# A change to a kernel

A Trainium2 kernel in Tile for eight cores. Each change is traced through the code before it is run; then its result is given, and at the end why.

## The inputs

From the reference program:

~~~python
D_MODEL = 2048
BATCH = 1
SEQ = 256
DEPTH = 1
CHUNK = 64
EPS = 1e-6
A_WIDTH = D_MODEL
A_GROUPS = 8
A_GROUP_W = A_WIDTH // A_GROUPS
A_BLOCK = 128
B_HEAD_DIM = 128
B_HEADS = D_MODEL // B_HEAD_DIM
KV_LATENT = D_MODEL // 4
IDX_HEADS = D_MODEL // 128
IDX_DIM = 64
TOPK_MAX = 256
Q_BLOCK = 128
D_FF = ((8 * D_MODEL + 3 * 256 - 1) // (3 * 256)) * 256
SPLIT_SIZES = (2 * A_WIDTH, B_HEADS * B_HEAD_DIM, KV_LATENT, IDX_HEADS * IDX_DIM, IDX_DIM, IDX_HEADS, 2 * D_MODEL)
N_IN = 2 * A_WIDTH + B_HEADS * B_HEAD_DIM + KV_LATENT + IDX_HEADS * IDX_DIM + IDX_DIM + IDX_HEADS + 2 * D_MODEL
kernel_name = "hybrid_gmlp_dsa_block"
_first_inputs = setup_float32
_narrow_inputs = setup_float32
~~~

The reference program's inputs, by name, type and shape, before any split over the cores:

~~~text
x: bfloat16 [1, 256, 2048]
norm1_g: bfloat16 [1, 2048]
w_in: bfloat16 [1, 2048, 11856]
a_ln_g: bfloat16 [1, 2048]
a_ln_b: bfloat16 [1, 2048]
a_w_s: bfloat16 [1, 8, 128, 128]
a_b_s: bfloat16 [1, 8, 128]
kv_norm_g: bfloat16 [1, 512]
w_uk: bfloat16 [1, 512, 16, 128]
w_uv: bfloat16 [1, 512, 16, 128]
w_oa: bfloat16 [1, 2048, 2048]
w_ob: bfloat16 [1, 2048, 2048]
w_out: bfloat16 [1, 2048, 2048]
norm2_g: bfloat16 [1, 2048]
w_ff_gate: bfloat16 [1, 2048, 5632]
w_ff_up: bfloat16 [1, 2048, 5632]
w_ff_down: bfloat16 [1, 5632, 2048]
final_g: bfloat16 [2048]
~~~

## The kernel

This version passes the check below. Lines that stand in the diff are not repeated here, as marked.

~~~python
import numpy as np
import concourse.bass as bass
import concourse.tile as tile
from concourse import mybir
BF = mybir.dt.bfloat16
F32 = mybir.dt.float32
ACT = mybir.ActivationFunctionType
ALU = mybir.AluOpType
AX = mybir.AxisListType
PEE = mybir.EngineType.PE
PLE = mybir.EngineType.Pool
SPE = mybir.EngineType.SP
C8 = ("core_a", "core_b", "hbm")
NEG = -1.0e30
GONE = -3.0e38
G = [list(range(8))]
EPS = 1e-6
def input_shard_spec():
    return {
        "a_ln_g": (None, C8),
        "a_ln_b": (None, C8),
        "a_w_s": (None, C8, None, None),
        "a_b_s": (None, C8, None),
        "w_uk": (None, None, C8, None),
        "w_uv": (None, None, C8, None),
        "w_oa": (None, None, C8),
        "w_ob": (None, None, C8),
        "w_out": (None, None, C8),
        "norm2_g": (None, C8),
        "w_ff_gate": (None, None, C8),
        "w_ff_up": (None, None, C8),
        "w_ff_down": (None, None, C8),
        "final_g": (C8,),
    }
def _tables():
    t = np.zeros((128, 128 + 32 + 64), np.float32)
    t[:, :128] = np.eye(128)
    for p in range(128):
        t[p, 128 + p % 32] = 1.0
        for rt in range(4):
            half, h2 = rt // 2, rt % 2
            t[p, 160 + rt * 16 + 2 * (4 * half + p // 32) + h2] = 1.0
    rep = np.zeros((32, 128), np.float32)
    for p in range(32):
        for r in range(4):
            rep[p, r * 32 + p] = 1.0
    adm = np.zeros((8, 32, 256), np.float32)
    key = np.arange(256) // 64
    for c in range(8):
        for i in range(32):
            pos = (i // 16) * 128 + c * 16 + i % 16
            adm[c, i] = np.where(key <= pos // 64, 0.0, NEG)
    return t, rep, adm
def kernel(tc, ins, outs):
    nc = tc.nc
    import ml_dtypes
    t_np, rep_np, adm_np = _tables()
    t_d = nc.inline_tensor(t_np, name="tbl")
    id_d = nc.inline_tensor(np.eye(128).astype(ml_dtypes.bfloat16), name="idt")
    rep_d = nc.inline_tensor(rep_np, name="rept")
    adm_d = nc.inline_tensor(adm_np, name="admt")
    with (
        tc.sbuf_pool(name="const", bufs=1) as cp,
        tc.sbuf_pool(name="wts", bufs=1) as wp,
        tc.sbuf_pool(name="acts", bufs=1) as ap,
        tc.sbuf_pool(name="tmp", bufs=2) as tp,
        tc.psum_pool(name="ps", bufs=1) as pp,
    ):
        ea = ap.tile([128, 2, 2048], BF, name="ea")
        eb = ap.tile([128, 2, 8, 256], BF, name="eb")
        ec = ap.tile([128, 2, 8, 256], BF, name="ec")
        ed = ap.tile([128, 2, 8, 256], BF, name="ed")
        qi = cp.tile([128, 8, 32], F32, name="qi")
        kT = cp.tile([128, 8, 32], F32, name="kT")
        cT = cp.tile([128, 8, 128], BF, name="cT")
        vsa = cp.tile([128, 8, 2, 6], F32, name="vsa")
        bias = cp.tile([128, 2, 256], BF, name="bias")
        hst = cp.tile([128, 8, 2], F32, name="hst")
# ... lines 79 to 85 stand in the diff
    ea, eb, ec, ed, qi, kT, cT, vsa, bias, hst, s_all = shared
    x = ins["x"]
    wv = ins["w_in"][0].rearrange("(k p) n -> p k n", p=128)
    SYNC = mybir.DependencyInfo(mybir.DependencyClass.Sync, mybir.DependencyReason.DATA)
    sems = list(cc.sems)
    def exch(dst, src, pat, kind="repeat", **kw):
        sem = sems.pop(0)
        kw[kind] = pat
        inc = cc.remote_dma_broadcast_einops(dst, src, remote_sem=sem, **kw)
        cc.wait_inc(sem, inc, acquire=[dst])
# ... lines 96 to 107 stand in the diff
    for c in (0, 1):
        SY.dma_start(out=xn[:, :, c * 512 : (c + 1) * 512], in_=xr[:, :, c * 512 : (c + 1) * 512])
    S.dma_start(out=identb[:], in_=id_d[:, :])
# ... lines 111 to 116 stand in the diff
    w_qi = wp.tile([128, 16, 128], BF, name="w_qi", tag="t4", bufs=2)
    w_ck = wp.tile([128, 16, 128], BF, name="w_ck", tag="t4", bufs=2)
    def halves(t, src, n=2):
        w = 16 // n
        for i in range(n):
            ld(t[:, i * w : (i + 1) * w, :], src[:, i * w : (i + 1) * w])
    halves(w_qi, wv[:, :, bass.ds(pid * 128 + 6656, 128)])
    ld(w_kw[:], wv[:, :, slice(7680, 7760)])
    def big(name):
        return wp.tile([128, 16, 256], BF, name=name, tag="wbig", bufs=5)
    def wbig(name, off):
        t = big(name)
        halves(t, wv[:, :, bass.ds(pid * 256 + off, 256)])
        return t
    def wsq(name, key):
        t = big(name)
        halves(t, ins[key][0].rearrange("(k p) n -> p k n", p=128))
        return t
    w_v = wbig("w_v", 2048)
    tbl = cp.tile([128, 224], F32, name="tbl_s")
    SY.dma_start(out=tbl[:], in_=t_d[:, :])
    halves(w_ck, wv[:, :, bass.ds((pid // 2) * 128 + 6144, 128)])
    rep = cp.tile([32, 128], F32, name="rep_s")
    SY.dma_start(out=rep[:], in_=rep_d[:, :])
    adm = cp.tile([32, 256], F32, name="adm_s")
    SY.dma_start(out=adm[:], in_=adm_d[bass.ds(pid, 1), :, :].rearrange("a p k -> (a p) k"))
    w_q = wbig("w_q", 4096)
    small = cp.tile([8, 128], BF, name="small")
    SY.dma_start(out=small[0:4, :], in_=ins["kv_norm_g"][0].rearrange("(a p) -> a p", p=128))
    SY.dma_start(out=small[4:6, :], in_=ins["norm2_g"][0].rearrange("(a p) -> a p", p=128))
    wsn = cp.tile([128, 128], BF, name="wsn")
    SY.dma_start(out=wsn[:], in_=ins["a_w_s"][0, 0])
    lng = cp.tile([128, 256], BF, name="lng")
    SY.dma_start(out=lng[:], in_=ins["a_ln_g"][0:1, :].to_broadcast([128, 256]))
    lnb = cp.tile([128, 256], BF, name="lnb")
    SY.dma_start(out=lnb[:], in_=ins["a_ln_b"][0:1, :].to_broadcast([128, 256]))
    bs = cp.tile([128, 128], BF, name="bs")
    SY.dma_start(out=bs[:], in_=ins["a_b_s"][0, 0:1, :].to_broadcast([128, 128]))
    w_u = wbig("w_u", 0)
    w_uk = wp.tile([128, 4, 2, 128], BF, name="w_uk")
    ld(w_uk[:], ins["w_uk"][0].rearrange("(k p) h d -> p k h d", p=128))
    w_uv = wp.tile([128, 4, 256], BF, name="w_uv")
    ld(w_uv[:], ins["w_uv"][0].rearrange("(k p) h d -> p k (h d)", p=128))
    w_ga = wbig("w_ga", 7760)
    w_gb = wbig("w_gb", 9808)
    w_oa = wsq("w_oa_s", "w_oa")
    w_ob = wsq("w_ob_s", "w_ob")
    xo = cp.tile([128, 2, 256], BF, name="xo")
    SY.dma_start(out=xo[:], in_=xr[:, :, bass.ds(pid * 256, 256)])
# ... lines 166 to 173 stand in the diff
    ld(w_gu[:, :, 0:64], gv[:, :, 640:704])
    ld(w_gu[:, :, 64:128], uv_[:, :, 640:704])
    wdn = ins["w_ff_down"][0].rearrange("(r f) n -> r f n", r=8)
    w_d = []
    for j in range(5):
        if j % 2 == 0:
            w_dt = wp.tile([128, 2, 8, 256], BF, name=f"w_d{j}", tag="wbig", bufs=5)
        w_d.append(w_dt[:, j % 2])
        ld(w_d[j], wdn[:, j * 128 : (j + 1) * 128, :].rearrange("r p n -> p r n"))
    w_dr = w_dt[0:64, 1]
    ld(w_dr, wdn[:, 640:704, :].rearrange("r p n -> p r n"))
    fg = cp.tile([128, 256], BF, name="fg")
    SY.dma_start(out=fg[:], in_=ins["final_g"][:].unsqueeze(0).to_broadcast([128, 256]))
# ... lines 187 to 194 stand in the diff
    V.memset(onesb[:], 1.0)
    mhalf = cp.tile([128, 4], F32, name="mhalf")
    V.memset(mhalf[:], -0.5)
    def acc(shape, name):
        return pp.tile(shape, F32, name=name, tag="acc", bufs=4)
    def ptr(shape, name, dt=BF):
        return pp.tile(shape, dt, name=name, tag="tr", bufs=2)
    def psm(shape, name, dt=F32):
        return pp.tile(shape, dt, name=name, tag="sm", bufs=2)
    def t1k(shape, name, dt=F32):
        return tp.tile(shape, dt, name=name, tag="t1k", bufs=6)
    def rsqrt(dst, src, scale):
        n = src.shape[-1]
        t = tp.tile([src.shape[0], n], F32, name="rs_t")
        V.tensor_scalar(out=t[:], in0=src, scalar1=scale, scalar2=EPS, op0=ALU.mult, op1=ALU.add)
        GP.tensor_tensor(out=dst, in0=t[:], in1=mhalf[0 : src.shape[0], 0:n], op=ALU.pow)
    def bcast(nat, name, n=2):
        d = t1k([128, n, 128], "bc_d")
        for a in range(n):
            V.tensor_scalar(out=d[:, a, :], in0=identf, scalar1=nat[:, a : a + 1], scalar2=None, op0=ALU.mult)
        ps = psm([128, n, 128], "bc_ps")
        PE.matmul(ps[:].rearrange("p a t -> p (a t)"), onesf[:], d[:].rearrange("p a t -> p (a t)"), start=True, stop=True)
        r = cp.tile([128, n, 128], F32, name=name)
# ... lines 218 to 224 stand in the diff
    g1f = cp.tile([128, 16], F32, name="g1f")
    V.tensor_copy(out=g1f[:], in_=pg1[:])
    xh = ap.tile([128, 16, 256], BF, name="xh")
    xl = eb[:].rearrange("p a r t -> p (a r) t")
    pq = acc([128, 256], "pq")
    pqv = pq[:].rearrange("p (s a t) -> p s a t", s=8, a=2)
# ... lines 231 to 237 stand in the diff
                PE.transpose(pt[:, k2, tt * 128 : (tt + 1) * 128], xn[:, tt, k * 128 : (k + 1) * 128], identb[:])
# ... lines 239 to 265 stand in the diff
        for k in range(16):
            PE.matmul(pw[:], src[:, k, :], w_kw[:, k, 64:80], start=(i == 0 and k == 0), stop=(i == 1 and k == 15))
    wix = cp.tile([32, 16], F32, name="wix")
    V.tensor_copy(out=wix[:], in_=pw[:])
    junk = tp.tile([128, 256], BF, name="junk", bufs=1)
    ss = cp.tile([128, 2], F32, name="ss")
    for tt in range(2):
        S.activation(out=ed[:, 0].rearrange("p r t -> p (r t)"), in_=xn[:, tt, :], func=ACT.Square, accum_out=ss[:, tt : tt + 1])
    rsx = cp.tile([128, 2], F32, name="rsx")
# ... lines 275 to 305 stand in the diff
        in0=kT[:].rearrange("p r (a t) -> p r a t", a=2),
# ... lines 307 to 416 stand in the diff
        if n == 0:
            pgt[i] = acc([128, 2, 256], "pg")
        w = (w_ga, w_gb)[i]
        for k in range(16):
            PE.matmul(pgt[i][:, n, :], w[:, k, n * 128 : (n + 1) * 128], xh[:, k, :], start=(k == 0), stop=(k == 15))
        gs = t1k([128, 256], "gs")
        V.tensor_tensor(out=gs[:], in0=pgt[i][:, n, :], in1=rxf, op=ALU.mult)
# ... lines 424 to 432 stand in the diff
        pat = acc([128, 2, 256], "pat")
        for h in range(2):
            PE.matmul(pat[:, h, 0:nk], qT[:, h, tt * 128 : (tt + 1) * 128], khT[:, h, 0:nk], start=True, stop=False)
            PE.matmul(pat[:, h, 0:nk], identb[:], bias[:, tt, 0:nk], start=False, stop=True)
# ... lines 437 to 447 stand in the diff
            pb = tp.tile([128, 256], BF, name="pb", bufs=4)
            V.tensor_scalar(out=pb[:, 0:nk], in0=pe_[:, h, 0:nk], scalar1=ri[:, h : h + 1], scalar2=None, op0=ALU.mult)
            pbs[tt, h] = pb
    def attend(tt):
        yb_own = tp.tile([128, 2, 128], BF, name="yb_own")
        pT = ptr([128, 2, 2, 128], "pT")
        for h in range(2):
            for a in range(tt + 1):
                PE.transpose(pT[:, h, a, :], pbs[tt, h][:, a * 128 : (a + 1) * 128], identb[:])
        pTs = tp.tile([128, 2, 2, 128], BF, name="pTs")
        V.tensor_copy(out=pTs[:, :, 0 : tt + 1, :], in_=pT[:, :, 0 : tt + 1, :])
        py = psm([128, 2, 128], "py")
        for h in range(2):
            for a in range(tt + 1):
# ... lines 462 to 471 stand in the diff
    for o in range(2):
        for k in range(16):
            PE.matmul(pa[:, o, :], w_oa[:, k, o * 128 : (o + 1) * 128], yav[:, k // 2, k % 2, :], start=(k == 0), stop=(k == 15))
        V.tensor_tensor(out=av[:, o, :], in0=pa[:, o, :], in1=gt[0][:, o, :], op=ALU.mult)
    for tt in range(2):
        ts = slice(tt * 128, (tt + 1) * 128)
        yv = eb[:, tt].rearrange("p r (n t) -> p r n t", n=2)
        pb_ = acc([128, 2, 128], "pb_")
        for o in range(2):
            for k in range(16):
                PE.matmul(pb_[:, o, :], w_ob[:, k, o * 128 : (o + 1) * 128], yv[:, k // 2, k % 2, :], start=(k == 0), stop=(k == 15))
        bm = t1k([128, 2, 128], "bm")
        V.tensor_tensor(out=bm[:], in0=pb_[:], in1=gt[1][:, :, ts], op=ALU.mult)
        m_own = tp.tile([128, 2, 128], BF, name="m_own")
        V.tensor_tensor(out=m_own[:], in0=bm[:], in1=av[:, :, ts], op=ALU.add)
        gather(ec[:, tt], m_own[:].rearrange("p n t -> p (n t)"))
    hnat, hTs = [], []
    hst_own = cp.tile([128, 2], F32, name="hst_own")
    for tt in range(2):
        ts = slice(tt * 128, (tt + 1) * 128)
        mv_ = ec[:, tt].rearrange("p r (n t) -> p r n t", n=2)
        ph = acc([128, 2, 128], "ph")
        for o in range(2):
            for k in range(16):
                PE.matmul(ph[:, o, :], w_out[:, k, o * 128 : (o + 1) * 128], mv_[:, k // 2, k % 2, :], start=(k == 0), stop=(k == 15))
        hT = cp.tile([128, 2, 128], F32, name=f"hT{tt}")
        V.tensor_tensor(out=hT[:], in0=ph[:], in1=xoT[:, :, ts], op=ALU.add)
        hg_own = tp.tile([128, 2, 128], BF, name="hg_own")
        for n in range(2):
            S.activation(out=hg_own[:, n, :], in_=hT[:, n, :], func=ACT.Copy, scale=kvg[:, 4 + n : 5 + n])
        gather(ed[:, tt], hg_own[:].rearrange("p n t -> p (n t)"))
        hTs.append(hT)
    for tt in range(2):
        phn = psm([128, 256], "phn")
        for n in range(2):
            PE.transpose(phn[:, n * 128 : (n + 1) * 128], hTs[tt][:, n, :], identf)
        hn_ = cp.tile([128, 256], F32, name=f"hn{tt}")
        V.tensor_copy(out=hn_[:], in_=phn[:])
        hnat.append(hn_)
        S.activation(out=junk[:], in_=hn_[:], func=ACT.Square, accum_out=hst_own[:, tt : tt + 1])
    gather(hst[:], hst_own[:])
    hss = cp.tile([128, 2], F32, name="hss")
    V.tensor_reduce(out=hss[:], in_=hst[:].rearrange("p r a -> p a r"), axis=AX.X, op=ALU.add)
    rsh = cp.tile([128, 2], F32, name="rsh")
    rsqrt(rsh[:], hss[:], 1.0 / 2048)
    fbuf = [ea[:, 0], ea[:, 1], eb[:, 0], eb[:, 1], ec[:, 0], ec[:, 1]]
    fbuf = [f.rearrange("p (r t) -> p r t", r=8) if i < 2 else f for i, f in enumerate(fbuf)]
    hv = ed[:].rearrange("p a r (n t) -> p a (r n) t", n=2)
    rhf = None
    for j in range(6):
        f_own = tp.tile([128, 256], BF, name="f_own")
        pgu = acc([128, 2, 256], "pgu")
        if j == 0:
            for tt in range(2):
                for i, w in enumerate((w_g, w_up)):
                    for k in range(16):
                        PE.matmul(pgu[:, i, tt * 128 : (tt + 1) * 128], w[:, k, 0:128], hv[:, tt, k, :], start=(k == 0), stop=(k == 15))
            rhf = bcast(rsh, "rhb")[:].rearrange("p a t -> p (a t)")
        elif j < 5:
            for i, w in enumerate((w_g, w_up)):
                for k in range(16):
                    PE.matmul(pgu[:, i, :].rearrange("p (a t) -> p a t", a=2), w[:, k, j * 128 : (j + 1) * 128], hv[:, :, k, :], start=(k == 0), stop=(k == 15))
        else:
            for k in range(16):
                PE.matmul(pgu[:, 0, :].rearrange("p (a t) -> p a t", a=2), w_gu[:, k, :], hv[:, :, k, :], start=(k == 0), stop=(k == 15))
        gu = t1k([128, 2, 256], "gu") if False else tp.tile([128, 2, 256], F32, name="gu")
        sg = tp.tile([128, 256], F32, name="sg")
        if j < 5:
            V.tensor_tensor(out=gu[:], in0=pgu[:], in1=rhf.unsqueeze(1).to_broadcast([128, 2, 256]), op=ALU.mult)
            S.activation(out=sg[:], in_=gu[:, 0, :], func=ACT.Silu)
            V.tensor_tensor(out=f_own[:], in0=sg[:], in1=gu[:, 1, :], op=ALU.mult)
        else:
            V.memset(f_own[64:128, :], 0.0)
            V.tensor_tensor(out=gu[0:64, 0, :], in0=pgu[0:64, 0, :], in1=rhf[0:64, :], op=ALU.mult)
            V.tensor_tensor(out=gu[0:64, 1, :], in0=pgu[64:128, 0, :], in1=rhf[64:128, :], op=ALU.mult)
            S.activation(out=sg[0:64, :], in_=gu[0:64, 0, :], func=ACT.Silu)
            V.tensor_tensor(out=f_own[0:64, :], in0=sg[0:64, :], in1=gu[0:64, 1, :], op=ALU.mult)
        gather(fbuf[j], f_own[:])
    for tt in range(2):
        pd = acc([128, 256], "pd")
        for j in range(6):
            for r in range(8):
                n = 128 if j < 5 else 64
                PE.matmul(pd[:], fbuf[j][0:n, r, tt * 128 : (tt + 1) * 128], w_d[j][:, r, :] if j < 5 else w_dr[:, r, :], start=(j == 0 and r == 0), stop=(j == 5 and r == 7))
        h2 = t1k([128, 256], "h2")
        V.tensor_tensor(out=h2[:], in0=pd[:], in1=hnat[tt][:], op=ALU.add)
        s_own = tp.tile([128, 1], F32, name="s_own")
        S.activation(out=junk[:], in_=h2[:], func=ACT.Square, accum_out=s_own[:])
        o_own = tp.tile([128, 256], BF, name="o_own")
        V.tensor_tensor(out=o_own[:], in0=h2[:], in1=fg[:], op=ALU.mult)
        gather(s_all[:, tt, :].unsqueeze(2), s_own[:])
        gather(ed[:, tt], o_own[:])
    for tt in range(2):
        so = tp.tile([128, 1], F32, name="so")
        V.tensor_reduce(out=so[:], in_=s_all[:, tt, :], axis=AX.X, op=ALU.add)
        rf = tp.tile([128, 1], F32, name="rf")
        rsqrt(rf[:], so[:], 1.0 / 2048)
        res = xh[:].rearrange("p (a k) t -> p a (k t)", a=2)[:, tt, :]
        V.tensor_scalar(out=res, in0=ed[:, tt].rearrange("p r t -> p (r t)"), scalar1=rf[:], scalar2=None, op0=ALU.mult)
        S.dma_start(out=out[0, tt * 128 : (tt + 1) * 128, :], in_=res)
~~~

## The check

Each version is built for the chip and then run in the instruction-level simulator with its race detector on. The run must end, and the outputs must be finite and agree with the reference within bounds. A version can fail by a data race, a semaphore race, a deadlock, NaN or inf, wrong values, a read of memory that it has not written, or a refusal by the build. The simulator fills memory that was never written with NaN and refuses most reads of bytes that still belong to an earlier tile. Tile gives a tile its slot at its first write; tiles of one tag take their slots in the order in which the code first writes them, while other ready work may be reordered; a deadlock over slots is found when the kernel is built. The race detector takes semaphore waits and drains, with what follows from them, as order. Queue order serves between TensorE's matmuls and transposes, except in the row-tile case below; on another engine it does not order a compute instruction's write after an earlier compute instruction's read, whatever the distance. It also counts as data races, when nothing orders them, two engines on one PSUM bank and 32-partition quadrant, reads included; two matmuls from different row tiles of one tiling mode into one bank and quadrant; and two Pool instructions in which different Q7 cores both read or both write the same 16 partitions, the cores being counted from each operand's start partition. A wait on an engine's compute instruction covers its earlier compute instructions. Most reads of SBUF or PSUM bytes last written under another tensor's name are refused, padding included.

## Change 1, to the kernel above

~~~diff
--- before.py
+++ after.py
@@ -79,7 +79,7 @@
         s_all = cp.tile([128, 2, 8], F32, name="s_all")
         shared = [ea, eb, ec, ed, qi, kT, cT, vsa, bias, hst, s_all]
         with tc.collective(replica_groups=G, shared_outs=[t[:] for t in shared], sems=24) as cc:
-            with tc.manual_schedule(engines={PEE, PLE, SPE}):
+            with tc.manual_schedule(engines={PEE, PLE, SPE, mybir.EngineType.DVE, mybir.EngineType.Activation}):
                 _body(tc, nc, ins, outs[0], cc, cp, wp, ap, tp, pp, shared, t_d, id_d, rep_d, adm_d)
 def _body(tc, nc, ins, out, cc, cp, wp, ap, tp, pp, shared, t_d, id_d, rep_d, adm_d):
     V, S, PE, GP, SY = nc.vector, nc.scalar, nc.tensor, nc.gpsimd, nc.sync
@@ -96,12 +96,15 @@
     def gather(dst, src):
         exch(dst, src, "R p t -> S p R t")
     paced = []
+    SCALE = 128.0 ** -0.5
     def ld(out, in_):
         d = SY.dma_start(out=out, in_=in_)
         if len(paced) >= 3:
             tc.add_manual_dep(d.ins, paced[-3].ins.name, SYNC, reason="pace")
         paced.append(d)
-    xn = ea
+    w_g = wp.tile([128, 16, 640], BF, name="w_g")
+    w_up = wp.tile([128, 16, 640], BF, name="w_up")
+    xn = w_up[:].rearrange("p k n -> p (k n)")[:, 0:4096].rearrange("p (a d) -> p a d", a=2)
     xr = x[0].rearrange("(a p) d -> p a d", p=128)
     identb = cp.tile([128, 128], BF, name="identb")
     g1n = cp.tile([16, 128], BF, name="g1n")
@@ -111,6 +114,11 @@
     S.dma_start(out=g1n[:], in_=ins["norm1_g"][0].rearrange("(k p) -> k p", p=128))
     for c in (2, 3):
         S.dma_start(out=xn[:, :, c * 512 : (c + 1) * 512], in_=xr[:, :, c * 512 : (c + 1) * 512])
+    zeros = w_g[:].rearrange("p k n -> p (k n)")[:, 0:512]
+    V.memset(zeros, 0.0)
+    tiny = cp.tile([128, 1], F32, name="tiny")
+    V.memset(tiny[:], 0.0)
+    S.activation(out=tiny[:], in_=tiny[:], func=ACT.Gelu_apprx_tanh)
     pid = SY.partition_id()
     vpid = V.partition_id()
     w_kw = wp.tile([128, 16, 80], BF, name="w_kw")
@@ -166,8 +174,6 @@
     w_out = wsq("w_out_s", "w_out")
     gv = ins["w_ff_gate"][0].rearrange("(k p) n -> p k n", p=128)
     uv_ = ins["w_ff_up"][0].rearrange("(k p) n -> p k n", p=128)
-    w_g = wp.tile([128, 16, 640], BF, name="w_g")
-    w_up = wp.tile([128, 16, 640], BF, name="w_up")
     w_gu = wp.tile([128, 16, 128], BF, name="w_gu", tag="t4", bufs=2)
     halves(w_g, gv[:, :, 0:640], 4)
     halves(w_up, uv_[:, :, 0:640], 4)
@@ -187,8 +193,6 @@
     identf = tbl[:, 0:128]
     esel = tbl[:, 128:160]
     hmask = tbl[:, 160:224].rearrange("p (r h) -> p r h", r=4)
-    zeros = ec[:, 1, 0:2, :].rearrange("p r t -> p (r t)")
-    V.memset(zeros, 0.0)
     onesf = cp.tile([128, 128], F32, name="onesf")
     V.memset(onesf[:], 1.0)
     onesb = cp.tile([128, 1], BF, name="onesb")
@@ -218,7 +222,7 @@
         V.tensor_copy(out=r[:], in_=ps[:])
         return r
     pwarm = acc([128, 512], "pwarm")
-    for _ in range(9):
+    for _ in range(5):
         PE.matmul(pwarm[:], zeros[:, 0:128], zeros, start=True, stop=True)
     pg1 = ptr([128, 16], "pg1")
     PE.transpose(pg1[:], g1n[:], identb[0:16, 0:16])
@@ -231,7 +235,7 @@
     def qi_mm(src, k, start, stop):
         PE.matmul(pqv, w_qi[:, k, :], src[:, k, :].rearrange("p (a s t) -> p s a t", a=2, s=8), start=start, stop=stop)
     for kg in range(8):
-        pt = ptr([128, 2, 256], "pt")
+        pt = ptr([128, 2, 256], "pt") if kg % 2 else psm([128, 2, 256], "pt", BF)
         for k2 in range(2):
             for tt in range(2):
                 k = kg * 2 + k2
@@ -239,27 +243,28 @@
         for k2 in range(2):
             k = kg * 2 + k2
             S.activation(out=xh[:, k, :], in_=pt[:, k2, :], func=ACT.Copy, scale=g1f[:, k : k + 1])
+        for k2 in range(2):
+            k = kg * 2 + k2
             V.scalar_tensor_tensor(out=xl[:, k, :], in0=pt[:, k2, :], scalar=g1f[:, k : k + 1], in1=xh[:, k, :], op0=ALU.mult, op1=ALU.subtract)
     for k in range(16):
         qi_mm(xh, k, k == 0, False)
     for k in range(16):
         qi_mm(xl, k, False, k == 15)
-    qi_own = cp.tile([128, 8, 32], F32, name="qi_own")
-    V.tensor_copy(out=qi_own[:].rearrange("p s t -> p (s t)"), in_=pq[:])
-    exch(qi[:], qi_own[:], "R p S t -> S p R t", kind="rearrange")
-    wkd = ec[:, 0].rearrange("p r t -> p (r t)").rearrange("p (k a d) -> p k a d", k=16, a=2)
-    V.tensor_copy(out=wkd, in_=w_kw[:, :, 0:64].unsqueeze(2).to_broadcast([128, 16, 2, 64]))
     xos = []
     for nm, src in (("xoh", xh[:]), ("xol", xl)):
         t = cp.tile([128, 16, 2, 16], BF, name=nm)
         V.tensor_copy(out=t[:], in_=src.rearrange("p k (a r t) -> p k a r t", a=2, r=8)[:, :, :, bass.ds(vpid, 1), :].rearrange("p k a r t -> p k a (r t)"))
         xos.append(t[:].rearrange("p k a t -> p k (a t)"))
-    pk = psm([128, 32], "pk")
+    qi_own = cp.tile([128, 8, 32], F32, name="qi_own")
+    V.tensor_copy(out=qi_own[:].rearrange("p s t -> p (s t)"), in_=pq[:])
+    exch(qi[:], qi_own[:], "R p S t -> S p R t", kind="rearrange")
+    pk = psm([64, 32], "pk")
     for i, src in enumerate(xos):
         for k in range(16):
-            PE.matmul(pk[:], wkd[:, k].rearrange("p a d -> p (a d)"), src[:, k, :], start=(i == 0 and k == 0), stop=(i == 1 and k == 15))
+            PE.matmul(pk[:], w_kw[:, k, 0:64], src[:, k, :], start=(i == 0 and k == 0), stop=(i == 1 and k == 15))
     kT_own = cp.tile([128, 32], F32, name="kT_own")
-    V.tensor_copy(out=kT_own[:], in_=pk[:])
+    for i in range(2):
+        V.tensor_copy(out=kT_own[i * 64 : (i + 1) * 64, :], in_=pk[:])
     gather(kT[:], kT_own[:])
     pw = psm([32, 16], "pw")
     for i, src in enumerate(xos):
@@ -275,31 +280,29 @@
     rsqrt(rsx[:], ss[:], 1.0 / 2048)
     vg = cp.tile([128, 2, 256], F32, name="vg", tag="C2", bufs=1)
     vst = cp.tile([128, 2, 6], F32, name="vst")
-    for tt in range(2):
+    xck = ed[:, 1].rearrange("p r t -> p (r t)").rearrange("p (k t) -> p k t", k=16)
+    V.tensor_copy(out=xck, in_=xh[:, :, bass.ds((vpid % 2) * 128, 128)])
+    def v_half(tt):
         pv = acc([128, 256], "pv")
         for k in range(16):
             PE.matmul(pv[:], xh[:, k, tt * 128 : (tt + 1) * 128], w_v[:, k, :], start=(k == 0), stop=(k == 15))
         S.activation(out=vg[:, tt, :], in_=pv[:], func=ACT.Gelu_apprx_tanh, scale=rsx[:, tt : tt + 1])
-        V.bn_stats(out=vst[:, tt, :], in_=vg[:, tt, :])
-    gather(vsa[:].rearrange("p r a s -> p r (a s)"), vst[:].rearrange("p a s -> p (a s)"))
+    v_half(0)
+    psm_w = psm([128, 16], "psm_w")
+    PE.matmul(psm_w[:], rep[:], wix[:], start=True, stop=True)
+    wm = cp.tile([128, 4, 16], F32, name="wm")
+    V.tensor_tensor(out=wm[:], in0=hmask, in1=psm_w[:].unsqueeze(1).to_broadcast([128, 4, 16]), op=ALU.mult)
+    wrt = cp.tile([128, 4], F32, name="wrt")
+    V.tensor_reduce(out=wrt[:], in_=wm[:], axis=AX.X, op=ALU.add)
     rxb = bcast(rsx, "rxb")
     rxf = rxb[:].rearrange("p a t -> p (a t)")
-    xck = ed[:, 1].rearrange("p r t -> p (r t)").rearrange("p (k t) -> p k t", k=16)
-    V.tensor_copy(out=xck, in_=xh[:, :, bass.ds((vpid % 2) * 128, 128)])
+    nsr = cp.tile([128, 2], F32, name="nsr")
+    V.tensor_scalar(out=nsr[:], in0=rsx[:], scalar1=-SCALE, scalar2=None, op0=ALU.mult)
+    psr = cp.tile([128, 2], F32, name="psr")
+    V.tensor_scalar(out=psr[:], in0=rsx[:], scalar1=SCALE, scalar2=None, op0=ALU.mult)
     rxc = cp.tile([128, 128], F32, name="rxc")
     V.tensor_copy(out=rxc[:], in_=rxf[:, bass.ds((vpid % 2) * 128, 128)])
-    pc = acc([128, 128], "pc")
-    for k in range(16):
-        PE.matmul(pc[:], w_ck[:, k, :], xck[:, k, :], start=(k == 0), stop=(k == 15))
-    c_own = cp.tile([128, 128], BF, name="c_own")
-    V.tensor_tensor(out=c_own[:], in0=pc[:], in1=rxc[:], op=ALU.mult)
-    gather(cT[:], c_own[:])
-    qT = cp.tile([128, 2, 256], BF, name="qT")
-    pqq = acc([128, 2, 256], "pqq")
-    for n in range(2):
-        for k in range(16):
-            PE.matmul(pqq[:, n, :], w_q[:, k, n * 128 : (n + 1) * 128], xh[:, k, :], start=(k == 0), stop=(k == 15))
-        V.tensor_tensor(out=qT[:, n, :], in0=pqq[:, n, :], in1=rxf, op=ALU.mult)
+    v_half(1)
     kTs = cp.tile([128, 2, 8, 16], F32, name="kTs")
     V.tensor_tensor(
         out=kTs[:].rearrange("p a r t -> p r a t"),
@@ -307,110 +310,112 @@
         in1=rxb[:].rearrange("p a (r t) -> p r a t", r=8),
         op=ALU.mult,
     )
-    psm_w = psm([128, 16], "psm_w")
-    PE.matmul(psm_w[:], rep[:], wix[:], start=True, stop=True)
-    wm = cp.tile([128, 4, 16], F32, name="wm")
-    V.tensor_tensor(out=wm[:], in0=hmask, in1=psm_w[:].unsqueeze(1).to_broadcast([128, 4, 16]), op=ALU.mult)
-    wrt = cp.tile([128, 4], F32, name="wrt")
-    V.tensor_reduce(out=wrt[:], in_=wm[:], axis=AX.X, op=ALU.add)
+    for tt in range(2):
+        V.bn_stats(out=vst[:, tt, :], in_=vg[:, tt, :])
+    gather(vsa[:].rearrange("p r a s -> p r (a s)"), vst[:].rearrange("p a s -> p (a s)"))
     psc = psm([32, 256], "psc")
-    pls, rls = [], []
+    rls = []
     for hh2 in range(2):
-        pl = acc([128, 2, 256], "pl")
         for half in range(2):
+            pl = acc([128, 256], "pl")
             pr = slice(hh2 * 64, (hh2 + 1) * 64)
-            PE.matmul(pl[:, half, :], qi[pr, half * 4 : (half + 1) * 4, :].rearrange("p r t -> p (r t)"), kTs[pr].rearrange("p a r t -> p (a r t)"), start=True, stop=True)
+            PE.matmul(pl[:], qi[pr, half * 4 : (half + 1) * 4, :].rearrange("p r t -> p (r t)"), kTs[pr].rearrange("p a r t -> p (a r t)"), start=True, stop=True)
             rt = half * 2 + hh2
             rl = tp.tile([128, 256], F32, name="rl", bufs=4)
-            V.tensor_scalar(out=rl[:], in0=pl[:, half, :], scalar1=0.0, scalar2=wrt[:, rt : rt + 1], op0=ALU.max, op1=ALU.mult)
+            V.tensor_scalar(out=rl[:], in0=pl[:], scalar1=0.0, scalar2=wrt[:, rt : rt + 1], op0=ALU.max, op1=ALU.mult)
             rls.append(rl)
+    pc = acc([128, 128], "pc")
+    for k in range(16):
+        PE.matmul(pc[:], w_ck[:, k, :], xck[:, k, :], start=(k == 0), stop=(k == 15))
+    c_own = cp.tile([128, 128], BF, name="c_own")
     for i, rl in enumerate(rls):
         PE.matmul(psc[:], esel, rl[:], start=(i == 0), stop=(i == 3))
+    V.tensor_tensor(out=c_own[:], in0=pc[:], in1=rxc[:], op=ALU.mult)
+    gather(cT[:], c_own[:])
     sc = cp.tile([32, 256], F32, name="sc")
     V.tensor_tensor(out=sc[:], in0=psc[:], in1=adm[:], op=ALU.add)
-    for it in range(8):
+    def topk():
+        nonlocal sc
         m8 = tp.tile([32, 8], F32, name="m8")
         V.max(out=m8[:], in_=sc[:])
         sn = t1k([32, 256], "sn")
         V.match_replace(out=sn[:], in_to_replace=m8[:], in_values=sc[:], imm_value=GONE)
         sc = sn
-    b0 = cp.tile([32, 256], F32, name="b0")
-    V.tensor_scalar(out=b0[:], in0=sc[:], scalar1=-2.0e38, scalar2=NEG, op0=ALU.is_gt, op1=ALU.mult)
-    b_own = cp.tile([32, 256], BF, name="b_own")
-    V.tensor_tensor(out=b_own[:], in0=b0[:], in1=adm[:], op=ALU.add)
-    uT = cp.tile([128, 2, 256], F32, name="uT")
-    pu = acc([128, 2, 256], "pu")
-    for n in range(2):
-        for k in range(16):
-            PE.matmul(pu[:, n, :], w_u[:, k, n * 128 : (n + 1) * 128], xh[:, k, :], start=(k == 0), stop=(k == 15))
-        us = t1k([128, 256], "us")
-        V.tensor_tensor(out=us[:], in0=pu[:, n, :], in1=rxf, op=ALU.mult)
-        S.activation(out=uT[:, n, :], in_=us[:], func=ACT.Gelu_apprx_tanh)
+    for _ in range(3):
+        topk()
     pws = ptr([128, 128], "pws")
     PE.transpose(pws[:], wsn[:], identb[:])
+    psml = ptr([128, 8], "psml")
+    PE.transpose(psml[:, 0:6], small[0:6, :], identb[0:6, 0:6])
     wsT = cp.tile([128, 128], BF, name="wsT")
     V.tensor_copy(out=wsT[:], in_=pws[:])
     V.memset(wsT[64:128, 0:64], 0.0)
+    kvg = cp.tile([128, 6], F32, name="kvg")
+    V.tensor_copy(out=kvg[:], in_=psml[:, 0:6])
     mv = cp.tile([128, 2, 2], F32, name="mv")
     rsv = cp.tile([128, 2], F32, name="rsv")
     for tt in range(2):
         V.bn_aggr(out=mv[:, tt, :], in_=vsa[:, :, tt, :])
     rsqrt(rsv[:], mv[:, :, 1], 1.0)
-    vn = cp.tile([128, 2, 256], BF, name="vn")
-    for tt in range(2):
-        v1 = t1k([128, 256], "v1")
-        V.tensor_scalar(out=v1[:], in0=vg[:, tt, :], scalar1=mv[:, tt, 0:1], scalar2=rsv[:, tt : tt + 1], op0=ALU.subtract, op1=ALU.mult)
-        v2 = t1k([128, 256], "v2")
-        V.tensor_tensor(out=v2[:], in0=v1[:], in1=lng[:], op=ALU.mult)
-        V.tensor_tensor(out=vn[:, tt, :], in0=v2[:], in1=lnb[:], op=ALU.add)
-    psv = acc([128, 2, 2, 128], "psv")
+    for _ in range(2):
+        topk()
+    nmv = cp.tile([128, 2], F32, name="nmv")
+    V.scalar_tensor_tensor(out=nmv[:], in0=mv[:, :, 0], scalar=-1.0, in1=rsv[:], op0=ALU.mult, op1=ALU.mult)
+    qT = cp.tile([128, 2, 256], BF, name="qT")
+    pqq = acc([128, 2, 256], "pqq")
     for n in range(2):
-        for tt in range(2):
-            PE.matmul(psv[:, n, tt, :], vn[:, tt, n * 128 : (n + 1) * 128], wsT[:], start=True, stop=True)
-    sv = cp.tile([128, 4, 128], F32, name="sv")
-    V.tensor_tensor(out=sv[:], in0=psv[:].rearrange("p n a t -> p (n a) t"), in1=bs[:].unsqueeze(1).to_broadcast([128, 4, 128]), op=ALU.add)
-    ya_own = cp.tile([128, 512], BF, name="ya_own")
-    V.tensor_tensor(out=ya_own[:], in0=sv[:].rearrange("p a t -> p (a t)"), in1=uT[:].rearrange("p a t -> p (a t)"), op=ALU.mult)
+        for k in range(16):
+            PE.matmul(pqq[:, n, :], w_q[:, k, n * 128 : (n + 1) * 128], xh[:, k, :], start=(k == 0), stop=(k == 15))
+    S.copy(out=qT[:], in_=pqq[:])
     cTf = cT[:].rearrange("p (k a) t -> p k (a t)", a=2)
-    psml = ptr([128, 8], "psml")
-    PE.transpose(psml[:, 0:6], small[0:6, :], identb[0:6, 0:6])
-    kvg = cp.tile([128, 6], F32, name="kvg")
-    V.tensor_copy(out=kvg[:], in_=psml[:, 0:6])
     csq = ec[:, 1, 0:4, :].rearrange("p r t -> p (r t)").rearrange("p (r t) -> p r t", r=8)
-    V.tensor_tensor(out=csq, in0=cT[:], in1=cT[:], op=ALU.mult)
+    S.activation(out=csq, in_=cT[:], func=ACT.Square)
     csv = csq.rearrange("p (k a) t -> p k a t", a=2)
+    cg = ec[:, 1, 4:8, :]
+    for k in range(4):
+        S.activation(out=cg[:, k, :], in_=cTf[:, k, :], func=ACT.Copy, scale=kvg[:, k : k + 1])
     pcs = psm([128, 2], "pcs")
     for a in range(2):
         for k in range(4):
             PE.matmul(pcs[:, a : a + 1], csv[:, k, a, :], onesb[:], start=(k == 0), stop=(k == 3))
     rsc = cp.tile([128, 2], F32, name="rsc")
+    topk()
     rsqrt(rsc[:], pcs[:], 1.0 / 512)
-    cg = ec[:, 1, 4:8, :]
-    for k in range(4):
-        S.activation(out=cg[:, k, :], in_=cTf[:, k, :], func=ACT.Copy, scale=kvg[:, k : k + 1])
+    for _ in range(2):
+        topk()
+    b0 = cp.tile([32, 256], F32, name="b0")
+    V.tensor_scalar(out=b0[:], in0=sc[:], scalar1=-2.0e38, scalar2=NEG, op0=ALU.is_gt, op1=ALU.mult)
+    b_own = cp.tile([32, 256], BF, name="b_own")
+    V.tensor_tensor(out=b_own[:], in0=b0[:], in1=adm[:], op=ALU.add)
+    exch(bias[:], b_own[:], "R (a t) s -> S (R t) a s", sizes={"a": 2})
     pkh = acc([128, 2, 256], "pkh")
     for h in range(2):
         for k in range(4):
             PE.matmul(pkh[:, h, :], w_uk[:, k, h, :], cg[:, k, :], start=(k == 0), stop=(k == 3))
-    rcb = bcast(rsc, "rcb")
-    khT = cp.tile([128, 2, 256], BF, name="khT")
-    for h in range(2):
-        V.tensor_tensor(out=khT[:, h, :], in0=pkh[:, h, :], in1=rcb[:].rearrange("p a t -> p (a t)"), op=ALU.mult)
-    vh = cp.tile([128, 2, 256], BF, name="vh")
     pvh = acc([128, 2, 256], "pvh")
     for a in range(2):
         for k in range(4):
             PE.matmul(pvh[:, a, :], cg[:, k, a * 128 : (a + 1) * 128], w_uv[:, k, :], start=(k == 0), stop=(k == 3))
-        V.tensor_scalar(out=vh[:, a, :], in0=pvh[:, a, :], scalar1=rsc[:, a : a + 1], scalar2=None, op0=ALU.mult)
-    exch(bias[:], b_own[:], "R (a t) s -> S (R t) a s", sizes={"a": 2})
-    ya = ea[:].rearrange("p a d -> p (a d)").rearrange("p (r t) -> p r t", r=8)
-    gather(ya, ya_own[:])
-    pxo = ptr([128, 2, 256], "pxo")
+    vh = cp.tile([128, 2, 256], BF, name="vh")
+    for a in range(2):
+        S.activation(out=vh[:, a, :], in_=pvh[:, a, :], func=ACT.Copy, scale=rsc[:, a : a + 1])
+    rcb = bcast(rsc, "rcb")
+    khT = cp.tile([128, 2, 256], BF, name="khT")
+    V.tensor_tensor(out=khT[:], in0=pkh[:], in1=rcb[:].rearrange("p a t -> p (a t)").unsqueeze(1).to_broadcast([128, 2, 256]), op=ALU.mult)
+    uT = cp.tile([128, 2, 256], F32, name="uT")
+    pu = acc([128, 2, 256], "pu")
     for n in range(2):
-        for tt in range(2):
-            PE.transpose(pxo[:, n, tt * 128 : (tt + 1) * 128], xo[:, tt, n * 128 : (n + 1) * 128], identb[:])
-    xoT = cp.tile([128, 2, 256], BF, name="xoT")
-    V.tensor_copy(out=xoT[:], in_=pxo[:])
+        for k in range(16):
+            PE.matmul(pu[:, n, :], w_u[:, k, n * 128 : (n + 1) * 128], xh[:, k, :], start=(k == 0), stop=(k == 15))
+    us = tp.tile([128, 2, 256], F32, name="gu")
+    V.tensor_tensor(out=us[:], in0=pu[:], in1=rxf.unsqueeze(1).to_broadcast([128, 2, 256]), op=ALU.mult)
+    S.activation(out=uT[:], in_=us[:], func=ACT.Gelu_apprx_tanh)
+    vn = cp.tile([128, 2, 256], BF, name="vn")
+    v1s = []
+    for tt in range(2):
+        v1 = t1k([128, 256], "v1", BF)
+        S.activation(out=v1[:], in_=vg[:, tt, :], func=ACT.Identity, scale=rsv[:, tt : tt + 1], bias=nmv[:, tt : tt + 1])
+        v1s.append(v1)
     gt = [cp.tile([128, 2, 256], BF, name=f"g{nm}") for nm in "ab"]
     pgt = [None, None]
     def gate(i, n):
@@ -424,9 +429,6 @@
         th = tp.tile([128, 256], BF, name="th")
         S.activation(out=th[:], in_=gs[:], func=ACT.Tanh, scale=0.5)
         V.tensor_scalar(out=gt[i][:, n, :], in0=th[:], scalar1=0.5, scalar2=0.5, op0=ALU.mult, op1=ALU.add)
-    gate(0, 0)
-    gate(0, 1)
-    SCALE = 128.0 ** -0.5
     pats, pbs = [], {}
     for tt in range(2):
         nk = 128 * (tt + 1)
@@ -437,11 +439,11 @@
         mx = tp.tile([128, 2], F32, name="mx")
         V.reduce_max(out=mx[:], in_=pat[:, :, 0:nk], axis=AX.X)
         nm = tp.tile([128, 2], F32, name="nm")
-        V.tensor_scalar(out=nm[:], in0=mx[:], scalar1=-SCALE, scalar2=None, op0=ALU.mult)
+        V.tensor_scalar(out=nm[:], in0=mx[:], scalar1=nsr[:, tt : tt + 1], scalar2=None, op0=ALU.mult)
         sm = tp.tile([128, 2], F32, name="sm_")
         pe_ = t1k([128, 2, 256], "pe_", BF)
         for h in range(2):
-            S.activation(out=pe_[:, h, 0:nk], in_=pat[:, h, 0:nk], func=ACT.Exp, bias=nm[:, h : h + 1], scale=SCALE, accum_out=sm[:, h : h + 1])
+            S.activation(out=pe_[:, h, 0:nk], in_=pat[:, h, 0:nk], func=ACT.Exp, bias=nm[:, h : h + 1], scale=psr[:, tt : tt + 1], accum_out=sm[:, h : h + 1])
         ri = tp.tile([128, 2], F32, name="ri")
         V.reciprocal(out=ri[:], in_=sm[:])
         for h in range(2):
@@ -462,10 +464,32 @@
                 PE.matmul(py[:, h, :], vh[:, a, h * 128 : (h + 1) * 128], pTs[:, h, a, :], start=(a == 0), stop=(a == tt))
         S.copy(out=yb_own[:], in_=py[:])
         gather(eb[:, tt], yb_own[:].rearrange("p n t -> p (n t)"))
+    gate(0, 0)
+    attend(0)
+    gate(0, 1)
+    attend(1)
+    for tt in range(2):
+        v2 = t1k([128, 256], "v2", BF)
+        V.tensor_tensor(out=v2[:], in0=v1s[tt][:], in1=lng[:], op=ALU.mult)
+        V.tensor_tensor(out=vn[:, tt, :], in0=v2[:], in1=lnb[:], op=ALU.add)
+    psv = acc([128, 2, 2, 128], "psv")
+    for n in range(2):
+        for tt in range(2):
+            PE.matmul(psv[:, n, tt, :], vn[:, tt, n * 128 : (n + 1) * 128], wsT[:], start=True, stop=True)
+    sv = cp.tile([128, 4, 128], F32, name="sv")
+    V.tensor_tensor(out=sv[:], in0=psv[:].rearrange("p n a t -> p (n a) t"), in1=bs[:].unsqueeze(1).to_broadcast([128, 4, 128]), op=ALU.add)
+    ya_own = cp.tile([128, 512], BF, name="ya_own")
+    V.tensor_tensor(out=ya_own[:], in0=sv[:].rearrange("p a t -> p (a t)"), in1=uT[:].rearrange("p a t -> p (a t)"), op=ALU.mult)
+    ya = ea[:].rearrange("p a d -> p (a d)").rearrange("p (r t) -> p r t", r=8)
+    gather(ya, ya_own[:])
     gate(1, 0)
-    attend(0)
     gate(1, 1)
-    attend(1)
+    pxo = ptr([128, 2, 256], "pxo")
+    for n in range(2):
+        for tt in range(2):
+            PE.transpose(pxo[:, n, tt * 128 : (tt + 1) * 128], xo[:, tt, n * 128 : (n + 1) * 128], identb[:])
+    xoT = cp.tile([128, 2, 256], BF, name="xoT")
+    V.tensor_copy(out=xoT[:], in_=pxo[:])
     yav = ya.rearrange("p r (n t) -> p r n t", n=2)
     av = cp.tile([128, 2, 256], F32, name="av")
     pa = acc([128, 2, 256], "pa")
~~~

### Trace

1. Hunks, in order.
 - `manual_schedule` now also fixes DVE and Activation order.
 - `w_g`/`w_up` are created early; `xn` becomes 4096 elements of `w_up`, `zeros` 512 of `w_g`; new `tiny`; `SCALE` moves up.
 - Old `zeros` (in `ec`) and old `w_g`/`w_up` lines go; warm-up is 5 matmuls instead of 9.
 - `pt` alternates tags `sm` and `tr`; both ACT copies precede both DVE ops.
 - `wkd` (in `ec[:, 0]`) goes; `pk` is [64, 32], copied twice; `xos` precedes the `qi` exchange.
 - V path becomes `v_half`; `xck` moves up; `nsr`, `psr` are new; `pl` is four tiles of `acc`.
 - `topk()` is spread 3+2+1+2; `qT`, `csq`, `vh`, `v1` go to ACT; `qT` loses its `rxf` factor; `us` uses name `gu`; `ya` and `xoT` go after attention.
 - Softmax takes `nsr`/`psr`.

2. `xn` in `w_up`. Four column pieces of 512 come from SY (c=0,1) and ACT (c=2,3), covering 2048 columns for both token tiles. Transposes and the Square passes read them, still under `w_up`'s name. The later `halves(w_up, uv_..., 4)` overwrites all 16 k rows, and Tile tracks that write against the earlier reads. The same holds for `V.memset(zeros, 0.0)`, read by `pwarm` and then overwritten by `halves(w_g, ...)`.

3. Can SY stall in a cycle over these loads? The `wbig` order is w_v, w_q, w_u, w_ga, w_gb in five slots, then w_oa after w_v, w_ob after w_q, w_out after w_u, and three `w_d` tiles after w_ga, w_gb, w_oa. `w_out` now waits for `pu`. PE up to `pu` needs w_uk and w_uv, both issued before w_ga, and `adm` and `rep`, issued earlier still. Only xo, w_oa and w_ob and later loads stand behind, and their readers (`pxo`, `pa`, `pb_`) follow `pu`. `w_g` and `w_up` wait for reads long past. No cycle.

4. Shared buffers that peers write. Is local scratch still in use when a peer's data arrives?
 - `eb` holds `xl`, read by `qi_mm(xl)` on PE and the `xol` copy on DVE. A peer's `yb_own` needs every core's `bias`; the local `b_own` comes on DVE after the `xol` copy and depends through `psc` and `qi` on the PE reads. Ordered.
 - `ec[:, 1]` holds `csq` and `cg`, read by `pcs`, `pkh`, `pvh`. A peer's `m_own` needs this core's `yb_own`, copied from `py`, a later PE product; a wait on it covers the earlier matmuls.
 - `ed` holds the Square dump and `xck`. A peer's `hg_own` needs this core's `m_own`, behind `pb_` on PE and behind ACT's Tanh through `gt`. Covered.
 - `ea` now has no local use before `gather(ya, ...)`.

5. Semaphores. Gathers: qi, kT, vsa, cT, bias, two yb, ya, two m, two hg, hst, six f, then s and o twice: 8+5+6+4 = 23, against `sems=24`. Every core pops in the same code order.

6. `pk`. M=64 from `w_kw[:, k, 0:64]`; 32 accumulating matmuls with one start and one stop. Copies go from partitions 0–63 to 0–63 and 64–127, one PSUM input each, both halves written before `gather(kT[:], ...)`. The existing line reading `pgu[64:128]` into `gu[0:64]` is the same kind of shift. The result equals the duplicated weights' result.

7. `pt`. [128, 2, 256] bf16 is 1 KiB, within one bank; 4+2+2 banks stay eight. ACT reads k2=1 while DVE could read k2=0 of the same bank: the Tile tracker serialises two engines on one bank of one tensor, so the pair does not meet.

8. Fixed order and slots in code order.
 - `acc`, up to pa: pwarm, pq, pv, pv, four pl, pc, pqq, pkh, pvh, pu, pat, pat, pgt, psv, pgt, pa. The fullest stretch is the four pl. Fifth tile `pc` waits for earlier `pl` reads by DVE, which need `wrt`, computed before `pl`.
 - `sm`: pk, pw, psm_w, bc_ps, psc, pcs, bc_ps, py; two suffice since each is read before the tile two later.
 - `tr`: pws and psml fill both slots and are copied out before `pT`.

9. `t1k` with six slots deserves a count. After `rxb`: bc_d 0, sn 1–8, bc_d 9, v1 10 and 11, pe_ 12 and 13, gs 14 and 15, v2 16. If slots rotated strictly, v2 number 16 would want v1 number 10's slot, whose last read is that very instruction: `in0=v1s[tt][:]`. Does Tile rotate? It gives slots from a free pool at first write. At v2 the live tiles are the two v1; pe_ was consumed by `pb`, and both gs by Tanh, all earlier in code. Four slots can be had, so the long-held v1 does not block.

10. Top-k. `nonlocal sc` refers to `_body`'s variable, assigned before the first call; 3+2+1+2 = 8 rounds, 64 values removed as before. Each `sn` is read by the next round or `b0`; no other `t1k` tile is first written in between.

11. Softmax arithmetic. Before, `qT` carried the query's rsx. Now `pat` is unscaled and partition p of tile tt is query token p, matching `psr[:, tt]` and `nsr[:, tt]`. Exp receives SCALE·rsx·(pat−max). The mask of about −1e30 times a positive rsx still gives zero, and an admitted key exists in each row, so the max is an unmasked value.

12. Other values. `nmv` = −mean·rsv, and Identity with scale `rsv` and bias `nmv` gives (v−mean)·rsv. `v1` in bf16 rounds before a result already rounded to bf16. `khT` broadcasts `rcb` over h; `vh` takes `rsc[:, a]` for token tile a. `kvg` is written before `cg`. An ACTIVATE takes [128,1] pointer scale and bias, and ACT may read PSUM. `gu` has the same shape for `us`.

13. DVE pairs. New two-input ops start at partition 0, so no mixed-quadrant pair arises. Pool gains no new kind of operation. SBUF growth is small, in `tiny`, `nsr`, `psr`, `nmv`.

14. Weighing: no fault found. The riskiest accesses are the v1 tiles held across later `t1k` tiles, closed by allocation from the free pool, and `xn` in `w_up`, closed by Tile's tracking of `halves(w_up, ...)`. The hidden lines leave some doubt. The version is expected to pass.

Verdict before the run: it passes the check (chance of passing: 73 in 100).

### Result

The version deadlocked.

~~~text
concourse.bass_interp.DeadlockException: Deadlock detected!
Tile w_oa_s_187 (needed by I-188, InstDMACopy from kernel.py::101) is waiting for a slot of tag 'wbig' of pool 'wts' (bufs=5); all of that tag's slots are held by w_ga_181, w_gb_184, w_q_160, w_u_174, w_v_149.
If the tiles on a line above must be live at the same time, raise bufs= for their tag or give some of them another tag.
Core 0, ins I-189, InstDMACopy from kernel.py::101 deadlocked waiting for instruction I-188, InstDMACopy from kernel.py::101 to start in instruction I-189
Core 0, ins I-191, InstDMACopy from kernel.py::101 deadlocked waiting for instruction I-188, InstDMACopy from kernel.py::101 to start in instruction I-191
Core 0, ins I-194, InstDMACopy from kernel.py::173 deadlocked waiting for instruction I-192, InstDMACopy from kernel.py::101 to start in instruction I-194
Core 0, ins I-196, InstDMACopy from kernel.py::101 deadlocked waiting for instruction I-194, InstDMACopy from kernel.py::173 to start in instruction I-196
Core 0, ins I-197, InstDMACopy from kernel.py::101 deadlocked waiting for instruction I-191, InstDMACopy from kernels/tile
~~~

## Trying a fix

The message says w_oa_s_187 lacks a `wbig` slot: w_v, w_q, w_u, w_ga and w_gb hold all five. I-188 holds its `ld`; I-189, I-191 and I-194 (kernel.py::173, likely the `xo` load) queue behind. The rest is cut. Releasing w_v needs `v_half`, hence `xh`, hence transposes of `xn`. Now `xn` lies in `w_up`, and `halves(w_up, ...)` precedes those transposes in the code. Tile therefore makes them read the later weights, and that load stands behind w_oa on fixed SP: a cycle. `zeros` in `w_g` has the same slip: `pwarm` follows `halves(w_g, ...)`. The weights must be loaded after `pwarm` and after the last `xn` read, the Square pass. Moving the whole FFN load block there keeps its SP order and pacing.

~~~diff
--- before.py
+++ after.py
@@ -173,22 +173,4 @@
     SY.dma_start(out=xo[:], in_=xr[:, :, bass.ds(pid * 256, 256)])
     w_out = wsq("w_out_s", "w_out")
-    gv = ins["w_ff_gate"][0].rearrange("(k p) n -> p k n", p=128)
-    uv_ = ins["w_ff_up"][0].rearrange("(k p) n -> p k n", p=128)
-    w_gu = wp.tile([128, 16, 128], BF, name="w_gu", tag="t4", bufs=2)
-    halves(w_g, gv[:, :, 0:640], 4)
-    halves(w_up, uv_[:, :, 0:640], 4)
-    ld(w_gu[:, :, 0:64], gv[:, :, 640:704])
-    ld(w_gu[:, :, 64:128], uv_[:, :, 640:704])
-    wdn = ins["w_ff_down"][0].rearrange("(r f) n -> r f n", r=8)
-    w_d = []
-    for j in range(5):
-        if j % 2 == 0:
-            w_dt = wp.tile([128, 2, 8, 256], BF, name=f"w_d{j}", tag="wbig", bufs=5)
-        w_d.append(w_dt[:, j % 2])
-        ld(w_d[j], wdn[:, j * 128 : (j + 1) * 128, :].rearrange("r p n -> p r n"))
-    w_dr = w_dt[0:64, 1]
-    ld(w_dr, wdn[:, 640:704, :].rearrange("r p n -> p r n"))
-    fg = cp.tile([128, 256], BF, name="fg")
-    SY.dma_start(out=fg[:], in_=ins["final_g"][:].unsqueeze(0).to_broadcast([128, 256]))
     identf = tbl[:, 0:128]
     esel = tbl[:, 128:160]
@@ -277,4 +259,22 @@
     for tt in range(2):
         S.activation(out=ed[:, 0].rearrange("p r t -> p (r t)"), in_=xn[:, tt, :], func=ACT.Square, accum_out=ss[:, tt : tt + 1])
+    gv = ins["w_ff_gate"][0].rearrange("(k p) n -> p k n", p=128)
+    uv_ = ins["w_ff_up"][0].rearrange("(k p) n -> p k n", p=128)
+    w_gu = wp.tile([128, 16, 128], BF, name="w_gu", tag="t4", bufs=2)
+    halves(w_g, gv[:, :, 0:640], 4)
+    halves(w_up, uv_[:, :, 0:640], 4)
+    ld(w_gu[:, :, 0:64], gv[:, :, 640:704])
+    ld(w_gu[:, :, 64:128], uv_[:, :, 640:704])
+    wdn = ins["w_ff_down"][0].rearrange("(r f) n -> r f n", r=8)
+    w_d = []
+    for j in range(5):
+        if j % 2 == 0:
+            w_dt = wp.tile([128, 2, 8, 256], BF, name=f"w_d{j}", tag="wbig", bufs=5)
+        w_d.append(w_dt[:, j % 2])
+        ld(w_d[j], wdn[:, j * 128 : (j + 1) * 128, :].rearrange("r p n -> p r n"))
+    w_dr = w_dt[0:64, 1]
+    ld(w_dr, wdn[:, 640:704, :].rearrange("r p n -> p r n"))
+    fg = cp.tile([128, 256], BF, name="fg")
+    SY.dma_start(out=fg[:], in_=ins["final_g"][:].unsqueeze(0).to_broadcast([128, 256]))
     rsx = cp.tile([128, 2], F32, name="rsx")
     rsqrt(rsx[:], ss[:], 1.0 / 2048)
~~~

The transposes and Square passes now depend only on the x loads, and `pwarm` only on its memset. The FFN loads wait for those reads and stand after w_out on SP in the old order, so w_v can be released. No tile or byte is added, and the `wbig` order is the same. The deadlock may have hidden another fault, such as a peer's write over scratch or the long-held v1 slots of `t1k`; the count found neither, so a pass is likelier than not. Chance of passing: 80 in 100.

The patched version passed the check.

The run confirms that moving the FFN load block closes the deadlock; the patched version was not run on a chip. The patch cures the fault and keeps the change's borrowed tiles. It puts the load of `w_up` after the Square reads, which the sharing requires for the part of `w_up` that `xn` covers. Moving just the two `halves` calls, or separate scratch, was untested. The forecast's "depend only on the x loads" is false: the transposes also read `identb` and need `pt` slots.

## Why change 1 failed

The deciding rule is Tile's: it takes a tile's reads and writes in the order in which the code makes them. SY's fixed order comes from `manual_schedule`, whose engines include `SPE`. Before the change `xn` was `ea`, `zeros` lay in `ec`, and `w_g` and `w_up` were read only in the feed-forward loop. In the failing order `xn` would also have named weight data.

On a chip. The build stops while the instructions are being ordered, so no program exists and nothing reaches a chip.

The trace in hindsight. Step 2 went wrong: "Tile tracks that write against the earlier reads". The reads are not earlier, and neither is `pwarm`'s read of `zeros`, of which step 2 says the same. Step 3 built on it with "`w_g` and `w_up` wait for reads long past. No cycle", and step 14 named the same false tracking. Step 3 also put the readers of the later loads after `pu`, and so missed `pwarm` and the transposes. The order of lines was assumed; the hunk that drops only the two `wp.tile` lines keeps the `halves` calls above `identf`, which shows it.

Step 3 did list the five slots and w_oa's wait correctly. Step 8's `sm` list leaves out the four even-`kg` `pt` tiles that precede `pk`; with two slots read in turn this changes nothing. The 23 exchanges in step 5 recount correctly.

To carry over. When a change borrows a tile as scratch before its real load, check that every scratch reader stands above that load in the code. If not, the readers wait on the load and name its data, and with a fixed DMA queue any slot wait ahead of it can close a cycle.
